# A change to a kernel

A Trainium2 kernel in raw Bass. Each change is traced through the code before it is run; then its result is given, and at the end why.

## The inputs

From the reference program:

~~~python
D_MODEL = 1024
BATCH = 1
SEQ = 512
DEPTH = 1
DEC_BATCH = 1
DEC_SEQ = 1024
PAST_LEN = 128
D_RNN = 1280
N_LRU_BLOCKS = 8
LRU_BLOCK = D_RNN // N_LRU_BLOCKS
LRU_C = 8.0
LRU_CONV_W = 4
LRU_CONV_PAD = (2, 1)
HEAD_DIM = 128
N_HEADS = D_MODEL // HEAD_DIM
N_KV_HEADS = 2
GROUP = N_HEADS // N_KV_HEADS
WINDOW = 128
BLOCK = 128
N_BUCKETS = 32
MAX_DISTANCE = 128
Q_DIM = N_HEADS * HEAD_DIM
KV_DIM = N_KV_HEADS * HEAD_DIM
D_FF = 3 * D_MODEL
FFN_CONV_W = 3
FFN_CONV_PAD = (1, 1)
ALPHA = (2.0 * DEPTH) ** 0.25
BETA = (8.0 * DEPTH) ** -0.25
LN_EPS = 1e-5
NEG_INF = -1e30
SPLIT_SIZES = (D_RNN, D_RNN, Q_DIM, KV_DIM, KV_DIM, D_MODEL, D_MODEL)
SPLIT_IDX = tuple(sum(SPLIT_SIZES[:i + 1]) for i in range(len(SPLIT_SIZES) - 1))
D_IN = sum(SPLIT_SIZES)
V_OFF = 2 * D_RNN + Q_DIM + KV_DIM
kernel_name = "hybrid_rglru_swa_encoder"
~~~

The reference program's inputs, by name, type and shape:

~~~text
x_prompt: float32 [1, 512, 1024]
x_sample: float32 [1, 1024, 1024]
rel_table: float32 [32, 8]
w_in: float32 [1, 1024, 6144]
b_in: float32 [1, 6144]
w_lru_conv: float32 [1, 4, 1280]
b_lru_conv: float32 [1, 1280]
w_rg_a: float32 [1, 2, 8, 160, 160]
b_rg_a: float32 [1, 2, 8, 160]
w_rg_x: float32 [1, 2, 8, 160, 160]
b_rg_x: float32 [1, 2, 8, 160]
lru_lambda: float32 [1, 2, 1280]
w_lru_out: float32 [1, 1280, 1024]
attn_sink: float32 [1, 8]
w_attn_out: float32 [1, 1024, 1024]
w_o: float32 [1, 1024, 1024]
b_o: float32 [1, 1024]
ln1_g: float32 [1, 1024]
ln1_b: float32 [1, 1024]
w_up: float32 [1, 1024, 6144]
b_up: float32 [1, 6144]
w_ffn_conv: float32 [1, 3, 6144]
b_ffn_conv: float32 [1, 6144]
w_down: float32 [1, 3072, 1024]
b_down: float32 [1, 1024]
ln2_g: float32 [1, 1024]
ln2_b: float32 [1, 1024]
~~~

## The kernel

This version passes the check below. Parts that the changes do not touch are left out, as marked.

~~~python
import math
from contextlib import ExitStack, contextmanager
import numpy as np
import concourse.bass as bass
from concourse import mybir
F32 = mybir.dt.float32
F32R = mybir.dt.float32r
ALU = mybir.AluOpType
ACT = mybir.ActivationFunctionType
P = 128
D_MODEL = 1024
KD = D_MODEL // P
D_RNN = 1280
BLOCKS = 8
BLOCK_CH = D_RNN // BLOCKS
REST = BLOCK_CH - P
HALF = P // REST
RT = BLOCKS + BLOCKS // HALF
HEADS = 8
KV = 2
GROUP = HEADS // KV
D_FF = 3 * D_MODEL
FT = D_FF // P
FG = 4
NG = FT // FG
CH = 512
SLAB = RT * P
GATEW = BLOCK_CH * 4
BAND = 3 * P
# ... lines 30 to 36 left out
TMAX = max(SEQS)
COLS = {}
# ... lines 39 to 43 left out
    COLS[_name] = _at
    _at += _n
NCOLS = _at
# ... lines 47 to 54 left out
QKV_GROUP = ((0, 1, 2, 3, 1, 0), (0, 1, 0, 1, 0, 1))
TURN_BANK = (0, 4)
# ... lines 57 to 66 left out
SLOT = UP_SLOT + DOWN_SLOT
def slot_user(n):
    return next(back for back in range(1, 13) if SLOT[(n - back) % 12] == SLOT[n])
def first_slab(q, phase):
    return q * SLABS_SEQ + FIRST[phase]
# ... lines 72 to 93 left out
def build(nc, A, out):
    ctx = ExitStack()
    with ctx:
        base = 16512
        spot = [base]
        def place(name, shape, dtype=F32, at=None):
            size = int(np.prod(shape[1:])) * 4
            if at is None:
                at = spot[0]
                spot[0] = at + (size + 127) // 128 * 128
                assert spot[0] <= 229344, (name, spot[0])
            return nc.alloc_sbuf_tensor_at(name, shape, dtype, offset=at)
        def part(start):
            spot[0] = start
        cols = place("cols", [P, NCOLS])
        ident = place("ident", [P, P])
        small = place("small", [P, 240])
# ... lines 111 to 116 left out
        at_x = spot[0]
        wide = [place(f"X{n}", [P, KD, TMAX], F32R) for n in "HL"]
        turn = spot[0]
        decay_p = small[:, 0:2 * RT]
# ... lines 121 to 126 stand in the diff
        x_in1 = place("x_in1", [P, KD, SEQS[1]])
        part(at_x + 32 * 1024)
        narrow_yr = [place(f"YR{n}1", [P, RT - BLOCKS, SEQS[1]], F32R) for n in "HL"]
        part(at_x + 44 * 1024)
        lanes = [place(f"W{i}", [P, 2, SLAB], F32R) for i in (5, 6)]
        part(turn + 64 * 1024)
# ... lines 133 to 139 stand in the diff
        u_stack = place("u_stack", [96, TMAX], F32R)
        at_sig = spot[0]
        sig = [place(f"sig{i}", [P, TMAX]) for i in range(4)]
        tau = [[place(f"tau{n}{i}", [P, TMAX]) for i in range(2)] for n in range(2)]
# ... lines 144 to 146 left out
        ur = [place("ur0", [P, TMAX])]
        ur_head = place("ur_head", [P, TMAX], F32R)
        ur_tail = place("ur_tail", [P, TMAX], F32R)
        gelu_gr = place("gelu_gr", [P, TMAX])
# ... lines 151 to 165 left out
        bias = place("bias", [P, GROUP, BAND])
# ... lines 167 to 191 left out
        HH = place("HH", [P, FG, TMAX], F32R)
        HL = place("HL", [P, FG, TMAX], F32R)
# ... lines 194 to 223 left out
        ps = ctx.enter_context(nc.psum_tensor("ps", [P, 8, CH], F32))
# ... lines 225 to 256 left out
        slab_done = sem("slab_done")
        cols_in = sem("cols_in")
        consts_in = sem("consts_in")
        consts_ready = sem("consts_ready")
# ... lines 261 to 272 left out
        pads_clear = of_each("pads_clear")
        proj_evac = of_each("proj_evac")
        gate_full = of_each("gate_full")
        gate_evac = of_each("gate_evac")
        raw_read = of_each("raw_read")
        u_split = of_each("u_split")
        stack_moved = of_each("stack_moved")
        rest_moved = of_each("rest_moved")
        conv_begun = of_each("conv_begun")
        input_gated = of_each("input_gated")
        decay_done = of_each("decay_done")
        q_ready = of_each("q_ready")
        root_done = of_each("root_done")
        scan_done = of_each("scan_done")
        y_ready = of_each("y_ready")
        y_stored = of_each("y_stored")
# ... lines 289 to 340 left out
        def col(name, i=0):
            c = COLS[name] + i
            return cols[:, bass.ds(c, 1)]
        class Order:
            def __init__(self, eng, s):
                self.eng, self.sem, self.count, self.turns = eng, s, 0, 0
            def __call__(self, ins):
                self.count += 1
                ins.then_inc(self.sem, 1)
                self.eng.wait_ge(self.sem, self.turns + self.count)
# ... lines 351 to 359 left out
        def end_phase(eng, number, wait=True):
            eng.drain().then_inc(phase_end, 1)
            if wait:
                eng.wait_ge(phase_end, 3 * number)
# ... lines 364 to 367 left out
        def side(buf, jj, T):
            at = (jj % 2) * T if is_short(T) else 0
# ... lines 370 to 374 left out
        REST_TILE = HALF
        order_lru = [("u", 0, REST_TILE), ("u", 0, 0), ("u", 0, 1),
                     ("gates", 0, 0), ("g", 0, 0), ("u", 0, 2), ("g", 0, REST_TILE),
                     ("gates", 0, 1), ("g", 0, 1), ("u", 0, 3),
                     ("gates", 0, 2), ("g", 0, 2), ("u", 1, 0),
                     ("gates", 0, 3), ("u", 1, REST_TILE), ("g", 0, 3), ("u", 1, 1),
                     ("gates", 1, 0), ("g", 1, 0), ("u", 1, 2),
                     ("gates", 1, 1), ("g", 1, 1), ("u", 1, 3),
# ... lines 383 to 390 stand in the diff
            at = slab_at[("gates", h, jj)] + 1
            out = []
            while at < len(order_lru) and order_lru[at][0] != "gates":
                out.append(order_lru[at])
                at += 1
            return out
        phases = ["lru", "attn", "mlp"]
# ... lines 398 to 401 left out
        def gate_banks(T):
            return 4 if is_short(T) else 2
        def gate_bank(i, T):
            return 4 + i % 4 if is_short(T) else 4 + 2 * (i % 2)
        def stack_rests(eng, q, T, h, jj):
            eng.wait_ge(u_split[q], channel_at[(h, REST_TILE)] + 1)
            rows = slice(REST * jj, REST * (jj + 1))
            for n, src in enumerate((ur_head, ur_tail, ur_head)):
                eng.dma_start(u_stack[REST * n:REST * (n + 1), 0:T].bitcast(F32), src[rows, 0:T].bitcast(F32)).then_inc(stack_moved[q], 16)
        def move_rest_gates(eng, q, T, h, jj):
            eng.wait_ge(gate_evac[q], 5 * (HALF * h + jj + 1) + gate_banks(T))
            for m in range(4):
                eng.dma_start(sigr[m][REST * jj:REST * (jj + 1), 0:T],
                              sig_rest[REST * m:REST * (m + 1), 0:T]).then_inc(rest_moved[q], 16)
# ... lines 416 to 419 left out
        def store_y(eng, q, T, h, jj):
            tile, number = feature_tile(h, jj), 5 * h + jj
            eng.wait_ge(y_ready[q], number + 2)
            eng.dma_start(yh_dram[q][tile, :, :], tau[number % 2][1][:, 0:T]).then_inc(y_stored[q], 16)
            eng.dma_start(yl_dram[q][tile, :, :], tau[number % 2][0][:, 0:T]).then_inc(y_stored[q], 16)
        with nc.Block() as block:
            @block.sync
            def _(sp):
                def load(s, slot, src, width=D_MODEL):
                    sp.wait_ge(split_done, s + 1)
                    sp.dma_start(raw[slot][:, 0:width], src).then_inc(raw_in[slot], 16)
                def save(s, slot, width=D_MODEL):
                    sp.wait_ge(split_done, s + 3)
                    sp.dma_start(w_split[s, :, :, 0:width], slabs[0][slot][:, :, 0:width].bitcast(F32)).then_inc(
                        w_saved[slot] if slot < 5 else wo_saved, 16)
                def fetch(free, s, slot, width=D_MODEL):
                    sp.wait_ge(slab_done, free)
# ... lines 437 to 445 stand in the diff
                    if kind == "gates" and jj:
                        moves_of_block(0, T, h, jj - 1)
                    if kind == "gates":
                        load(n, n % 2, A["w_gate"][HALF * h + jj, :, :], GATEW)
                        sp.dma_start(gs_raw[:, :], A["w_gate_rest"][HALF * h + jj, :, :]).then_inc(stack_in, 16)
                    else:
                        load(n, n % 2, A["w_" + kind][feature_tile(h, jj), :, :])
                    if n == 2:
                        sp.wait_ge(x_landed[KD // 2 - 1], 16)
                    if n >= 2:
                        save(n - 2, n % 2, width_of[n - 2])
                        if order_lru[n - 2][0] == "gates":
                            blk = HALF * order_lru[n - 2][1] + order_lru[n - 2][2]
                            sp.dma_start(gs_dram[blk, :, :], gs[:, :].bitcast(F32)).then_inc(gs_saved, 16)
# ... lines 460 to 464 left out
                def two_at_a_time(phase, array, width, width_ahead, between=lambda: None):
                    s0 = first_slab(0, phase)
                    for k in range(2):
                        load(s0 + k, k, array[k, :, :], width)
                        save(s0 + k - 2, k, width_ahead)
                        if phase == "attn" and order_lru[s0 + k - 2][0] == "gates":
                            sp.dma_start(gs_dram[blk, :, :], gs[:, :].bitcast(F32)).then_inc(gs_saved, 16)
# ... lines 472 to 476 left out
                def load_y(q, T):
                    sp.wait_ge(y_stored[q], 32 * (RT + 1))
                    sp.wait_ge(slab_done, first_slab(q, "y_lru") + 2)
                    for i in range(BLOCKS // 2):
                        for dst, src in zip(X[q], (yh_dram, yl_dram)):
                            for k in (2 * i, 2 * i + 1):
                                sp.dma_start(dst[:, k, 0:T].bitcast(F32), src[q][k, :, :]).then_inc(y_in[i][q], 16)
                    if q:
                        for dst, src in zip(YR[q], (yh_dram, yl_dram)):
                            sp.dma_start(dst[:, :, 0:T].bitcast(F32), src[q][BLOCKS:RT, :, :].rearrange("k p t -> p k t")).then_inc(y_in[4][q], 16)
# ... lines 487 to 556 left out
            def _(pool):
# ... lines 558 to 577 left out
                if True:
                    q, T = 0, SEQS[0]
                    s0 = first_slab(q, "lru")
                    gate = 0
                    for n, (kind, h, jj) in enumerate(order_lru):
                        ins = split(s0 + n, n % 2, 16 * ((s0 + n) // 2 + 1), GATEW if kind == "gates" else D_MODEL,
                                    use(0, "lru", n) - 1)
                        if kind == "gates":
                            order(ins)
                            gate += 1
                            ins = split_stack(16 * (BLOCKS * q + gate))
# ... lines 589 to 637 left out
                for k in range(KD):
                    x_q, head, tail = (z[:, k, 0:T] for z in (x_in[q], *X[q]))
                    pool.wait_ge(x_head_done, KD * q + k + 1)
                    pool.tensor_tensor(tail, x_q, head.bitcast(F32), ALU.subtract).then_inc(x_split, 1)
# ... lines 642 to 647 left out
            def _(pe):
                pe.sem_inc(slab_done, 2)
                def bank(group, c):
                    return ps[:, 2 * group + c, :]
                def product(group, T, nk, lhs, rhs, ready=None, part=None):
                    last = None
                    for k in part or range(nk):
                        if ready:
                            ready(k)
                        for n, (wl, xl) in enumerate(((0, 0), (0, 1), (1, 0))):
                            for c in chunks(T):
                                last = nc.tensor.matmul(bank(group, c), lhs(wl, k), rhs(xl, k, c),
                                                        start=(k == 0 and n == 0), stop=(k == nk - 1 and n == 2))
                    return last
                def slab_in(q, phase, n, g=0):
                    if q == 0:
                        pe.wait_ge(split_done, first_slab(q, phase) + 12 * g + n + 3)
# ... lines 665 to 670 left out
                def project(group, T, phase, n, nk=KD, rhs=x_rhs, ready=None, g=0):
                    slab_in(q, phase, n, g)
                    product(group, T, nk, slab_lhs(slot_of(q, phase, n)), rhs, ready).then_inc(slab_done, 1)
                for q, T in enumerate(SEQS):
# ... lines 675 to 681 stand in the diff
                        blk = HALF * h + jj
                        slab_in(q, "lru", n)
                        if q:
                            pe.wait_ge(stack_in, 16 * (BLOCKS + blk + 1))
                        pe.wait_ge(u_split[q], channel_at[(h, jj)] + 1)
# ... lines 687 to 689 left out
                        for m in range(5):
                            first = gate_bank(5 * blk + m, T)
                            pe.wait_ge(gate_evac[q], 5 * blk + m + 1)
# ... lines 693 to 698 left out
                            for c in chunks(T):
                                last = nc.tensor.matmul(ps[:, first + c, :], gs[:, m * P:(m + 1) * P],
                                                        u_stack[:, c * CH:(c + 1) * CH], start=False, stop=True)
                            last.then_inc(gate_full[q] if m < 4 else slab_done, 1)
                    for e in order_lru[AHEAD if q else 0:]:
                        if e[0] == "gates":
                            gates(e[1], e[2])
                        elif e == order_lru[0]:
                            proj(e, lambda k: pe.wait_ge(x_split, KD * q + k + 1))
                        else:
                            proj(e)
                        if q == 0 and e == order_lru[1]:
                            pe.wait_ge(consts_in, 48)
# ... lines 712 to 718 stand in the diff
                    end_phase(pe, end_of(q, "lru"), wait=False)
                    if q:
                        pe.wait_ge(cleared, 1)
                        pe.drain()
                    s0 = first_slab(q, "attn")
                    nb = T // P
                    per_block = 2 // len(chunks(T))
                    for kv in range(KV):
                        def turn_values():
# ... lines 728 to 730 left out
                            for t in range(nb):
                                last = nc.tensor.transpose(ps[:, TURN_BANK[kv] + t // 4, (t % 4) * P:(t % 4 + 1) * P],
                                                           qkv[0][:, t * P:(t + 1) * P], ident[:, :])
                            last.then_inc(v_turned[q], 1)
# ... lines 735 to 754 left out
                        def scores(n, heads):
                            lo, hi = max(0, n - 1), min(nb, n + 2)
                            blk = kv * nb + n
                            for hd in heads:
# ... lines 759 to 763 left out
                                for i, (a, b) in enumerate(((QH, KH), (QH, KL), (QL, KH))):
                                    last = nc.tensor.matmul(ps[:, hd % 2, 0:(hi - lo) * P], a[:, hd, n * P:(n + 1) * P],
                                                            b[:, lo * P:hi * P], start=(i == 0), stop=(i == 2))
                                last.then_inc(scores_full[q], 1)
                        def mixture_gates(n, side):
# ... lines 769 to 776 left out
                            for k in range(KD):
                                for i, (wl, xl) in enumerate(((0, 0), (0, 1), (1, 0))):
                                    last = nc.tensor.matmul(ps[:, 2 + side, :],
# ... lines 780 to 784 left out
                        def turn(n):
# ... lines 786 to 792 left out
                            for i in range(hi - lo):
                                if n:
                                    pe.wait_ge(pt_split[q], before)
                                for hd in range(GROUP):
                                    last = nc.tensor.transpose(ps[:, 4 + i, hd * P:(hd + 1) * P],
                                                               probs[blk % 2][:, hd, i * P:(i + 1) * P], ident[:, :])
                                last.then_inc(probs_turned[q], 1)
                        def mix_values(n):
# ... lines 801 to 805 left out
                            for i in range(hi - lo):
                                pe.wait_ge(pt_split[q], before + i + 1)
                                for j, (a, b) in enumerate(((VH, PTH), (VH, PTL), (VL, PTH))):
                                    last = nc.tensor.matmul(ps[:, 7, :], a[:, lo + i, :], b[:, i, :],
# ... lines 810 to 850 left out
                    TH = T // 2
                    def pair_of(tt):
                        return (tt + 2) % 4
                    def mixed_out(tt, k):
                        pair = pair_of(tt)
                        for n, (wl, xl) in enumerate(((0, 0), (0, 1), (1, 0))):
                            for f in range(2):
                                last = nc.tensor.matmul(ps[:, 2 * pair + f, :], X[q][xl][:, k, tt * P:(tt + 1) * P],
# ... lines 859 to 861 left out
                    def turn_back(side, k):
# ... lines 863 to 865 left out
                        for t in range(nt // 2):
                            last = nc.tensor.transpose(ps[:, 4 + 2 * side + k % 2, t * P:(t + 1) * P],
                                                       acc[:, side * nt // 2 + t, k * P:(k + 1) * P], ident[:, :])
                        last.then_inc(back[q], 1)
                    for k in range(KD):
                        slab_in(q, "w_o", k)
                        pe.wait_ge(mix_split[q], k + 3)
                        for tt in range(nt // 2):
                            if k == 0 and tt >= 2:
                                pe.wait_ge(prod_taken[q], 2 * KD + tt - 1)
                            last = mixed_out(tt, k)
                            if k == KD - 1:
                                last.then_inc(mixed_full[q], 1)
                    for tt in range(nt // 2, nt):
# ... lines 880 to 884 left out
                        for k in range(KD):
                            last = mixed_out(tt, k)
# ... lines 887 to 901 left out
                    def up_half(n, side):
                        at = side * TH
                        dst = ps[:, 2 * n + at // CH, at % CH:at % CH + TH]
                        slab_in(q, "mlp", n)
                        turns = BACK_AT[1] if n == 1 and side == 0 else ()
                        for k in range(KD):
# ... lines 908 to 912 left out
                            for i, (wl, xl) in enumerate(((0, 0), (0, 1), (1, 0))):
                                last = nc.tensor.matmul(dst, half(q, SLOT[n], wl)[:, k * P:(k + 1) * P],
# ... lines 915 to 917 left out
                    def down_part(g, tt, kk):
# ... lines 919 to 921 left out
                        for n, (wl, xl) in enumerate(((0, 0), (0, 1), (1, 0))):
                            for f in range(2):
                                last = nc.tensor.matmul(ps[:, 2 * pair + f, :], (HH, HL)[xl][:, kk, tt * P:(tt + 1) * P],
# ... lines 925 to 927 left out
                    def down(g, first):
                        for kk in range(FG):
                            for tt in range(first):
# ... lines 931 to 935 left out
                                last = down_part(g, tt, kk)
# ... lines 937 to 940 left out
                        for tt in range(first, nt):
# ... lines 942 to 945 left out
                            for kk in range(FG):
                                last = down_part(g, tt, kk)
                                if tt == nt - 1:
                                    last.then_inc(slab_done, 1)
                                elif kk == FG - 1:
                                    last.then_inc(down_full[q], 1)
# ... lines 952 to 955 left out
                    up_half(0, 1).then_inc(slab_done, 1)
                    up_half(1, 1).then_inc(slab_done, 1)
# ... lines 958 to 976 left out
            def _(act):
                order = Order(act, act_step)
                A1 = nc.scalar.activation
                def psum(group, T):
                    return ps[:, 2 * group:2 * group + T // CH, :].rearrange("p a b -> p (a b)")
# ... lines 982 to 988 left out
                def head_of_x(q, k):
                    act.wait_ge(x_landed[k // 2], 16 * (q + 1))
                    A1(X[q][0][:, k, 0:SEQS[q]], x_in[q][:, k, 0:SEQS[q]], ACT.Copy).then_inc(x_head_done, 1)
                load_x(0, 0, 2)
                act.dma_start(cols[:, :], A["cols"]).then_inc(cols_in, 16)
                load_x(0, 2)
                act.dma_start(onehot[:, :], A["onehot"]).then_inc(consts_in, 16)
# ... lines 996 to 1008 stand in the diff
                        A1(rel_row[:, :], ps[0:HEADS, 7, :], ACT.Copy).then_inc(rel_evac, 1)
                        act.wait_ge(rel_evac, 1)
                        act.dma_start(rel_rows[:, :], rel_row[:, :]).then_inc(rel_saved, 16)
                    def repeat_rows():
                        act.dma_start(rel_dram[:, :, :], bass.AP(rel_rows.tensor, 0, [[RELW, HEADS], [0, P], [1, RELW]])).then_inc(rel_stored, 16)
                    s0 = first_slab(q, "lru")
                    def take_projection(e, dst, func, b):
                        n = proj_at[e]
                        act.wait_ge(slab_done, s0 + slab_at[e] + 3)
# ... lines 1018 to 1034 stand in the diff
                            act.wait_ge(y_ready[q], last + 2)
                        take_projection(("g", h, jj), gelu_gr[:, 0:T] if jj == REST_TILE else side(gelu_g, jj, T),
                                        ACT.Gelu_apprx_tanh, col("b_g", feature_tile(h, jj)))
                    def take(kind, h, jj):
                        take_channels(h, jj) if kind == "u" else take_gelu(h, jj)
                    def decays(h, jj, r):
                        n, tile = 5 * h + jj, feature_tile(h, jj)
                        for d in range(2):
                            act.wait_ge(y_stored[q], 32 * n)
                            A1(tau[n % 2][d][:, 0:T], r[d], ACT.Tanh, scale=decay_n[:, bass.ds(d * RT + tile, 1)]).then_inc(decay_done[q], 1)
                        for d in range(2):
                            act.wait_ge(decay_done[q], 6 * n + d + 1)
                            A1(r[d], r[d], ACT.Exp, scale=decay_p[:, bass.ds(d * RT + tile, 1)]).then_inc(decay_done[q], 1)
                        for d in range(2):
                            act.wait_ge(decay_done[q], 6 * n + d + 3)
                            if d and jj < REST_TILE and not is_short(T):
                                act.wait_ge(rest_moved[q], 64 * (HALF * h + jj + 2))
                            A1(square(d, T), r[d], ACT.Square).then_inc(decay_done[q], 1)
                    def roots(h, jj):
                        n = 5 * h + jj
                        for d in range(2):
                            act.wait_ge(q_ready[q], 2 * n + d + 1)
                            A1(tau[n % 2][d][:, 0:T], tau[n % 2][d][:, 0:T], ACT.Sqrt).then_inc(root_done[q], 1)
                    take("u", 0, REST_TILE)
                    take("u", 0, 0)
                    stack_rests(act, q, T, 0, 0)
                    if q == 0:
                        make_constants()
# ... lines 1063 to 1069 stand in the diff
                            last = side_user(h, jj, T)
                            for m in range(4):
                                act.wait_ge(gate_full[q], 4 * blk + m + 1)
                                if last is not None:
                                    act.wait_ge(scan_done[q], 2 * last + 4)
                                A1(side(sig[m], jj, T), gate_psum(5 * blk + m, T), ACT.Sigmoid,
                                   bias=col("b_gate", 8 * m + blk)).then_inc(gate_evac[q], 1)
# ... lines 1077 to 1089 stand in the diff
                            if jj == HALF - 1:
                                store_y(act, q, T, h, jj - 1)
                            if h and jj == 0:
                                store_y(act, q, T, 0, REST_TILE)
                            if h == 0 and jj == HALF - 1:
                                take("u", 1, REST_TILE)
                            roots(h, jj)
# ... lines 1097 to 1102 left out
                        act.wait_ge(rest_moved[q], 64 * (HALF * h + HALF + 1))
# ... lines 1104 to 1109 left out
                    def evict(kv, n):
                        g = 6 * kv + n
                        act.wait_ge(slab_done, first_slab(q, "attn") + KV_AT[kv] + n + 3)
# ... lines 1113 to 1117 left out
                        src = psum(QKV_GROUP[kv][n], T)
                        if n >= 2:
                            A1(qkv[g % 2][:, 0:T], src, ACT.Identity, scale=SCALE,
                               bias=q_bias[:, GROUP * kv + n - 2:GROUP * kv + n - 1]).then_inc(qkv_evac[q], 1)
                        else:
                            A1(qkv[g % 2][:, 0:T], src, ACT.Identity,
                               bias=col("b_qkv", 10 - 2 * n + kv)).then_inc(qkv_evac[q], 1)
# ... lines 1125 to 1127 left out
                    act.wait_ge(raw_read[q], RT)
                    act.wait_ge(input_gated[q], RT - 1)
# ... lines 1130 to 1137 left out
                    def mix_gate(m, slab, src):
                        act.wait_ge(slab_done, slab + 3)
                        if m >= 2:
                            act.wait_ge(mix_stored[m % 2][q], 16 * (m // 2))
                        A1(mix_out[m % 2][:, 0:T], src, ACT.Identity, bias=col("b_mix", m)).then_inc(mix_taken[q], 1)
# ... lines 1143 to 1147 left out
                    for kv in range(KV):
# ... lines 1149 to 1161 left out
                        def exps(n):
# ... lines 1163 to 1166 left out
                            for hd in range(GROUP):
                                A1(probs[blk % 2][:, hd, 0:(hi - lo) * P], probs[blk % 2][:, hd, 0:(hi - lo) * P], ACT.Exp,
                                   bias=stat[:, 4 + hd:5 + hd], accum_out=stat[:, 8 + hd:9 + hd]).then_inc(act_step, 1)
# ... lines 1170 to 1244 left out
                    TH = T // 2
                    def load_x_tok(tt):
                        act.dma_start(x_tok[tt % 4], A[f"x{q}"][tt * P:(tt + 1) * P, :]).then_inc(x_tok_in[tt % 4][q], 16)
                    for tt in range(4):
                        if tt % 2 == 0:
                            act.wait_ge(slab_done, s0 + 1 + tt // 2)
# ... lines 1251 to 1254 left out
                    def normalise_token_tile(tt):
                        stat = ln_stat(tt % 4)
                        act.wait_ge(norm_ready[q], tt + 1)
                        A1(acc[:, tt, :], acc[:, tt, :], ACT.Identity, scale=stat[:, 3:4],
                           bias=stat[:, 4:5]).then_inc(normed[q], 1)
                    def take_back(half):
                        for k in range(KD):
# ... lines 1262 to 1265 left out
                            A1(x1[g % 2][:, 0:TH], ps[:, 4 + 2 * half + k % 2, 0:TH], ACT.Identity, scale=col("ln1_g", k),
                               bias=col("ln1_b", k)).then_inc(x1_made[q], 1)
                    for tt in range(nt):
# ... lines 1269 to 1273 left out
                        A1(ln_stat(tt % 4)[:, 2:3], ln_stat(tt % 4)[:, 1:2], ACT.Sqrt).then_inc(std_ready[q], 1)
                        normalise_token_tile(tt)
                    if q == 0:
                        act.wait_ge(wo_saved, 16 * 6)
                    for dst, name in ((g1_row, "ln1_g"), (b1_row, "ln1_b"), (down_row, "b_down")):
# ... lines 1279 to 1285 stand in the diff
                                act.wait_ge(slab_done, s0 + 12 * g + 2 * n + k + 3)
                                act.wait_ge(conv_done[q], 2 * FG * g + 2 * n + k + 1)
                                A1(dst[:, 1:T + 1], psum(k, T), ACT.Identity,
                                   bias=col("b_up", FT * k + FG * g + n)).then_inc(up_evac[q], 1)
                            act.wait_ge(conv_done[q], 2 * FG * g + 2 * n + 4)
                            A1(g_conv[:, 0:T], g_conv[:, 0:T], ACT.Gelu_apprx_tanh).then_inc(gelu_done[q], 1)
# ... lines 1292 to 1302 left out
                    for tt in range(nt):
# ... lines 1304 to 1306 left out
                        A1(stat[:, 2:3], stat[:, 4:5], ACT.Sqrt, scale=1.0 / D_MODEL, bias=eps).then_inc(std2[q], 1)
# ... lines 1308 to 1318 left out
            def _(dve):
                order = Order(dve, dve_step)
                V = nc.vector
                def psum(group, T):
                    return ps[:, 2 * group:2 * group + T // CH, :].rearrange("p a b -> p (a b)")
# ... lines 1324 to 1334 stand in the diff
                    order(V.tensor_tensor(s, s, e, ALU.mult))
                    order(V.tensor_tensor(s2, s, s, ALU.mult))
                    terms = 9
                    order(V.tensor_scalar(t0, s2, 1.0 / (2 * terms + 1), None, ALU.mult))
                    for k in range(terms - 1, 0, -1):
                        order(V.scalar_tensor_tensor(out=t0, in0=t0, scalar=1.0 / (2 * k + 1), in1=s2, op0=ALU.add, op1=ALU.mult))
                    order(V.scalar_tensor_tensor(out=t0, in0=t0, scalar=1.0, in1=s, op0=ALU.add, op1=ALU.mult))
                    order(V.tensor_scalar(t0, t0, -2.0, None, ALU.mult))
# ... lines 1343 to 1349 stand in the diff
                                         ALU.subtract), x_split, KD * q + k + 1)
                for q, T in enumerate(SEQS):
                    for s, n in ((scan_done, 2), (y_ready, 1)):
                        dve.sem_inc(s[q], n)
                    if q == 0:
                        for k in range(KD):
                            tail_of_x(0, k)
# ... lines 1357 to 1371 stand in the diff
                                tell(ins, raw_read[q], number + 1)
                    def split_channels(h, jj):
                        src, head, tail = (ur[h], ur_head, ur_tail) if jj == REST_TILE else (u[jj % 2], u_head, u_tail)
                        order(V.tensor_copy(head[:, 0:T], src[:, 0:T]))
                        tell(V.tensor_tensor(tail[:, 0:T], src[:, 0:T], head[:, 0:T].bitcast(F32), ALU.subtract),
                             u_split[q], channel_at[(h, jj)] + 1)
                    def decay_steps(h, jj, r, i, chan):
                        n = 5 * h + jj
                        order(V.tensor_tensor(i[0], i[0], chan[:, 0:T], ALU.mult))
                        tell(V.tensor_tensor(i[1], i[1], chan[:, 0:T], ALU.mult), input_gated[q], n + 1)
                        for d in range(2):
                            dve.wait_ge(decay_done[q], 6 * n + 5 + d)
# ... lines 1384 to 1390 stand in the diff
                            dve.wait_ge(root_done[q], 2 * n + d + 1)
                            order(V.tensor_tensor(i[d], i[d], tau_j[d], ALU.mult))
# ... lines 1393 to 1405 stand in the diff
                    convolve(0, 0)
                    split_channels(0, 0)
                    convolve(0, 1)
                    for h in range(2):
                        for jj in range(HALF):
                            blk = HALF * h + jj
                            if blk < BLOCKS - 1 and blk != HALF:
                                dve.wait_ge(slab_done, s0 + slab_at[("gates", h, jj)] + 3)
                                split_channels((blk + 1) // HALF, (blk + 1) % HALF)
                            dve.wait_ge(gate_evac[q], 5 * blk + 5 + gate_banks(T) - 1)
                            r_i = [side(z, jj, T) for z in sig]
                            decay_steps(h, jj, r_i[0:2], r_i[2:4], u[jj % 2])
                            if blk == HALF - 1:
                                convolve(1, REST_TILE)
                                split_channels(1, REST_TILE)
                            recur(h, jj, r_i[0:2], r_i[2:4], side(gelu_g, jj, T))
                            if jj < HALF - 1 and blk + 2 < BLOCKS:
                                convolve((blk + 2) // HALF, (blk + 2) % HALF)
                        dve.wait_ge(rest_moved[q], 64 * (HALF * h + HALF + 1))
                        r_i = [z[:, 0:T] for z in sigr]
# ... lines 1426 to 1434 stand in the diff
                        dve.drain()
                    for s, n in ((prod_taken, 2), (mix_split, 2), (conv_done, 2), (down_added, 1)):
                        dve.sem_inc(s[q], n)
                    nb = T // P
                    for kv in range(KV):
                        def split_values():
# ... lines 1441 to 1444 left out
                            tell(V.tensor_tensor(vl, vps, vh.bitcast(F32), ALU.subtract), v_split[q], kv + 1)
                        if kv == 0:
                            split_values()
                            dve.wait_ge(y_stored[q], 32 * (RT + 1))
# ... lines 1449 to 1478 left out
                        def normalise(n):
# ... lines 1480 to 1486 left out
                            for hd in range(GROUP):
                                ins = V.tensor_scalar(probs[blk % 2][:, hd, 0:w], probs[blk % 2][:, hd, 0:w],
# ... lines 1489 to 1549 left out
                    TH = T // 2
# ... lines 1551 to 1554 left out
                    def add_residual(tt):
                        if tt < nt - 1:
                            dve.wait_ge(mixed_full[q], tt + 1)
                        else:
                            dve.wait_ge(slab_done, s0 + KD + 2)
# ... lines 1560 to 1568 left out
                    def split_back(half):
                        at = slice(half * TH, (half + 1) * TH)
                        for k in range(KD):
# ... lines 1572 to 1574 left out
                            tell(V.tensor_tensor(X[q][1][:, k, at], x1[g % 2][:, 0:TH], X[q][0][:, k, at].bitcast(F32), ALU.subtract),
# ... lines 1576 to 1579 left out
                    for tt in range(nt):
                        if tt >= nt // 2 and tt + 2 < nt and nt > 4:
                            for t in (2 * (tt - nt // 2) + 4, 2 * (tt - nt // 2) + 5):
                                prepare(t)
                        if tt == nt - 1:
                            split_back(0)
# ... lines 1586 to 1592 stand in the diff
                        for at in (0, T + 1):
                            n_clear += 1
                            tell(V.memset(buf[:, at:at + 1], 0.0), pads_clear[q], n_clear)
                    def pair(g, n):
                        for k, (src, dst) in enumerate(((v_raw, v_conv), (g_raw, g_conv))):
                            tile = FT * k + FG * g + n
                            dve.wait_ge(up_evac[q], 2 * FG * g + 2 * n + k + 3)
                            order(V.tensor_scalar(dst[:, 0:T], src[:, 0:T], col("fconv_w", tile), col("fconv_b", tile),
                                                  ALU.mult, ALU.add))
                            order(V.scalar_tensor_tensor(out=dst[:, 0:T], in0=src[:, 1:T + 1], scalar=col("fconv_w", 2 * FT + tile),
# ... lines 1603 to 1608 left out
                        if n == 0:
                            dve.wait_ge(slab_done, s0 + 12 * g + 2)
# ... lines 1611 to 1613 left out
                    def wait_down(g, tt):
                        if tt < nt - 1:
                            dve.wait_ge(down_full[q], (nt - 1) * g + tt + 1)
                        else:
                            dve.wait_ge(slab_done, s0 + 12 * g + 14)
# ... lines 1619 to 1678 left out
def kernel(**inputs):
# ... lines 1680 to 1691 left out
    gates = np.concatenate([a["w_rg_a"][0], a["w_rg_x"][0]])
# ... lines 1693 to 1711 left out
        "b_u": per_feature(tiles(b_in[:D_RNN])), "b_g": per_feature(tiles(b_in[D_RNN:q0])),
        "conv_b": per_feature(tiles(a["b_lru_conv"][0])), "conv_w": per_feature(tiles(a["w_lru_conv"][0])),
        "lam": per_feature(tiles(a["lru_lambda"][0])),
# ... lines 1715 to 1743 left out
~~~

## The check

Each version is built for the chip and then run in the instruction-level simulator with its race detector on. The run must end, and the outputs must be finite and agree with the reference within bounds. A version can fail by a data race, a semaphore race, a deadlock, NaN or inf, wrong values, a read of memory that it has not written, or a refusal by the build. The simulator fills memory that was never written with NaN and refuses most reads of bytes that still belong to an earlier tile. The race detector takes semaphore waits and drains, with what follows from them, as order. Queue order serves between TensorE's matmuls and transposes, except in the row-tile case below; on another engine it does not order a compute instruction's write after an earlier compute instruction's read, whatever the distance. It also counts as data races, when nothing orders them, two engines on one PSUM bank and 32-partition quadrant, reads included; two matmuls from different row tiles of one tiling mode into one bank and quadrant; and two Pool instructions in which different Q7 cores both read or both write the same 16 partitions, the cores being counted from each operand's start partition. A wait on an engine's compute instruction covers its earlier compute instructions. Most reads of SBUF or PSUM bytes last written under another tensor's name are refused, padding included.

## Change 1, to the kernel above

~~~diff
--- before.py
+++ after.py
@@ -121,6 +121,9 @@
         decay_n = small[:, 2 * RT:4 * RT]
         q_bias = small[:, 4 * RT:4 * RT + HEADS]
         sm = 4 * RT + HEADS
+        conv_c = small[:, 113:113 + RT]
+        edge_l = small[:, 113 + RT:113 + 3 * RT]
+        edge_r = small[:, 113 + 3 * RT:113 + 4 * RT]
         lam_t = [small[:, 160 + 2 * RT * i:160 + 2 * RT * (i + 1)] for i in range(4)]
         part(at_x)
         narrow = [place(f"X{n}1", [P, KD, SEQS[1]], F32R) for n in "HL"]
@@ -133,7 +136,6 @@
         x_in = [place("x_in", [P, KD, TMAX]), x_in1]
         X = [wide, narrow]
         part(turn)
-        u_raw = place("u_raw", [P, TMAX + 4])
         u = [place(f"u{i}", [P, TMAX]) for i in range(2)]
         u_head = place("u_head", [P, TMAX], F32R)
         u_tail = place("u_tail", [P, TMAX], F32R)
@@ -383,8 +385,17 @@
                      ("gates", 1, 2), ("g", 1, 2), ("g", 1, REST_TILE),
                      ("gates", 1, 3), ("g", 1, 3)]
         slab_at = {e: i for i, e in enumerate(order_lru)}
-        proj_at = {e: i for i, e in enumerate([e for e in order_lru if e[0] != "gates"])}
+        proj_order = [e for e in order_lru if e[0] != "gates"]
+        proj_at = {e: i for i, e in enumerate(proj_order)}
+        gelu_at = {e: i for i, e in enumerate([e for e in order_lru if e[0] == "g"])}
         channel_at = {e[1:]: i for i, e in enumerate([e for e in order_lru if e[0] == "u"])}
+        def group_free(eng, q, p):
+            if p >= 2:
+                last = proj_order[p - 2]
+                if last[0] == "u":
+                    eng.wait_ge(raw_read[q], channel_at[last[1:]] + 1)
+                else:
+                    eng.wait_ge(proj_evac[q], gelu_at[last] + 1)
         def feature_tile(h, jj):
             return BLOCKS + h if jj == REST_TILE else HALF * h + jj
         def behind_gates(h, jj):
@@ -437,9 +448,12 @@
                     sp.dma_start(slabs[1][slot][:, :, 0:width].bitcast(F32), w_split[s, :, :, 0:width]).then_inc(w_landed[slot], 16)
                 def moves_of_block(q, T, h, jj):
                     if jj == 0:
-                        sp.wait_ge(y_ready[q], 5 * h + 1)
+                        stack_rests(sp, q, T, h, jj + 1)
+                        if h:
+                            sp.wait_ge(scan_done[q], 2 * REST_TILE + 4)
                     move_rest_gates(sp, q, T, h, jj)
-                    stack_rests(sp, q, T, h, jj + 1)
+                    if jj:
+                        stack_rests(sp, q, T, h, jj + 1)
                 T = SEQS[0]
                 width_of = [GATEW if e[0] == "gates" else D_MODEL for e in order_lru]
                 for n, (kind, h, jj) in enumerate(order_lru):
@@ -675,7 +689,7 @@
                     s0 = first_slab(q, "lru")
                     def proj(e, ready=None):
                         p, n = proj_at[e], slab_at[e]
-                        pe.wait_ge(proj_evac[q], p + 1)
+                        group_free(pe, q, p)
                         project(p % 2, T, "lru", n, ready=ready)
                     def gates(h, jj):
                         n = slab_at[("gates", h, jj)]
@@ -712,7 +726,7 @@
                             nc.tensor.matmul(ps[0:HEADS, 7, :], rel_tab[:, :], onehot[:, :], start=True, stop=True).then_inc(rel_mm, 1)
                     for m in range(EARLY):
                         if m < 2:
-                            pe.wait_ge(proj_evac[q], 20 + m + 1)
+                            group_free(pe, q, 20 + m)
                         else:
                             pe.wait_ge(gate_evac[q], 41 if m == 2 else 40 + gate_banks(T) - 1 if is_short(T) else 42)
                         project(m, T, "attn", m)
@@ -996,13 +1010,13 @@
                 act.dma_start(rel_tab[:, :], A["rel_tab"]).then_inc(consts_in, 16)
                 act.dma_start(ident[:, :], A["ident"]).then_inc(consts_in, 16)
                 for q, T in enumerate(SEQS):
-                    for s, n in ((proj_evac, 2), (gate_evac, gate_banks(T)), (rest_moved, 64), (y_stored, 32)):
+                    for s, n in ((gate_evac, gate_banks(T)), (rest_moved, 64), (y_stored, 32)):
                         act.sem_inc(s[q], n)
                     if q == 0:
                         for k in range(KD):
                             head_of_x(0, k)
                         act.wait_ge(cols_in, 16)
-                        act.wait_ge(consts_ready, 1)
+                        act.wait_ge(consts_ready, 2)
                         A1(lam_t[1], lam_t[0], ACT.Exp, scale=-1.0).then_inc(exp_lam, 1)
                     def make_constants():
                         act.wait_ge(rel_mm, 1)
@@ -1018,17 +1032,12 @@
                         A1(dst, psum(n % 2, T), func, bias=b).then_inc(proj_evac[q], 1)
                     def take_channels(h, jj):
                         e, k = ("u", h, jj), HALF * h + jj
-                        tile, number = feature_tile(h, jj), channel_at[(h, jj)]
-                        if number:
-                            act.wait_ge(raw_read[q], number)
-                        take_projection(e, u_raw[:, 2:T + 2], ACT.Identity, col("b_u", tile))
-                        act.wait_ge(proj_evac[q], proj_at[e] + 3)
-                        if number == 0:
-                            act.wait_ge(pads_clear[q], 2)
+                        tile = feature_tile(h, jj)
+                        act.wait_ge(slab_done, s0 + slab_at[e] + 3)
                         if jj < REST_TILE and k >= 2:
                             act.wait_ge(input_gated[q], 5 * ((k - 2) // HALF) + (k - 2) % HALF + 1)
-                        A1((ur[h] if jj == REST_TILE else u[jj % 2])[:, 0:T], u_raw[:, 0:T], ACT.Identity, scale=col("conv_w", tile),
-                           bias=col("conv_b", tile)).then_inc(conv_begun[q], 1)
+                        A1((ur[h] if jj == REST_TILE else u[jj % 2])[:, 0:T], psum(proj_at[e] % 2, T), ACT.Identity,
+                           scale=col("conv_w", 2 * RT + tile), bias=conv_c[:, tile:tile + 1]).then_inc(conv_begun[q], 1)
                     def take_gelu(h, jj):
                         last = 5 * (h - 1) + HALF if jj == REST_TILE else side_user(h, jj, T)
                         if last is not None and last >= 0:
@@ -1063,7 +1072,7 @@
                     take("u", 0, 1)
                     if q == 0:
                         act.wait_ge(rel_saved, 16)
-                        act.wait_ge(consts_ready, 2)
+                        act.wait_ge(consts_ready, 3)
                     for h in range(2):
                         for jj in range(HALF):
                             blk = HALF * h + jj
@@ -1077,13 +1086,12 @@
                             act.wait_ge(slab_done, s0 + slab_at[("gates", h, jj)] + 3)
                             act.wait_ge(rest_moved[q], 64 * (blk + 1))
                             if h and jj == 0:
-                                act.wait_ge(q_ready[q], 2 * REST_TILE + 2)
+                                roots(0, REST_TILE)
                             A1(sig_rest[:, 0:T], gate_psum(5 * blk + 4, T), ACT.Sigmoid,
                                bias=col("b_gate_rest", blk)).then_inc(gate_evac[q], 1)
                             if jj == HALF - 1:
                                 move_rest_gates(act, q, T, h, jj)
                             if h and jj == 0:
-                                roots(0, REST_TILE)
                                 store_y(act, q, T, 0, HALF - 1)
                             act.wait_ge(gate_evac[q], 5 * blk + 2 + gate_banks(T))
                             decays(h, jj, [side(r, jj, T) for r in sig[0:2]])
@@ -1279,7 +1287,7 @@
                         act.dma_start(dst[:, :], A[name].partition_broadcast(P)).then_inc(rows_in[q], 16)
                     take_back(1)
                     s0 = first_slab(q, "mlp")
-                    act.wait_ge(pads_clear[q], 6)
+                    act.wait_ge(pads_clear[q], 4)
                     with act.Fori(0, NG) as g:
                         for n in range(FG):
                             for k, dst in enumerate((v_raw, g_raw)):
@@ -1324,11 +1332,23 @@
                 def tell(ins, s, value):
                     ins.then_inc(s, 1)
                     dve.wait_ge(s, value)
+                def convolution_constants():
+                    b_u = cols[:, COLS["b_u"]:COLS["b_u"] + RT]
+                    w = [cols[:, COLS["conv_w"] + RT * k:COLS["conv_w"] + RT * (k + 1)] for k in range(4)]
+                    left = edge_l.rearrange("p (n two) -> p n two", two=2)
+                    order(V.tensor_tensor(left[:, :, 1], w[0], b_u, ALU.mult))
+                    order(V.tensor_tensor(left[:, :, 0], w[1], b_u, ALU.mult))
+                    order(V.tensor_tensor(left[:, :, 0], left[:, :, 0], left[:, :, 1], ALU.add))
+                    order(V.tensor_tensor(edge_r, w[3], b_u, ALU.mult))
+                    order(V.tensor_tensor(conv_c, w[2], b_u, ALU.mult))
+                    order(V.tensor_tensor(conv_c, conv_c, edge_r, ALU.add))
+                    order(V.tensor_tensor(conv_c, conv_c, left[:, :, 0], ALU.add))
+                    tell(V.tensor_tensor(conv_c, conv_c, cols[:, COLS["conv_b"]:COLS["conv_b"] + RT], ALU.add), consts_ready, 1)
                 def log_sigmoid_of_lambda():
                     lam = cols[:, COLS["lam"]:COLS["lam"] + 2 * RT]
                     t0, e, s, s2 = lam_t
                     order(V.tensor_scalar(t0, lam, -1.0, None, ALU.mult))
-                    tell(V.tensor_tensor(t0, t0, lam, ALU.max), consts_ready, 1)
+                    tell(V.tensor_tensor(t0, t0, lam, ALU.max), consts_ready, 2)
                     dve.wait_ge(exp_lam, 1)
                     order(V.tensor_scalar(s, e, 2.0, None, ALU.add))
                     order(V.reciprocal(s, s))
@@ -1343,7 +1363,7 @@
                     order(V.scalar_tensor_tensor(out=t0, in0=lam, scalar=0.0, in1=t0, op0=ALU.min, op1=ALU.add))
                     order(V.tensor_scalar(decay_p, t0, 8.0, None, ALU.mult))
                     order(V.tensor_scalar(q_bias, cols[:, COLS["b_qkv"]:COLS["b_qkv"] + HEADS], SCALE, None, ALU.mult))
-                    tell(V.tensor_scalar(decay_n, t0, -8.0, None, ALU.mult), consts_ready, 2)
+                    tell(V.tensor_scalar(decay_n, t0, -8.0, None, ALU.mult), consts_ready, 3)
                 def tail_of_x(q, k):
                     dve.wait_ge(x_head_done, KD * q + k + 1)
                     tell(V.tensor_tensor(X[q][1][:, k, 0:SEQS[q]], x_in[q][:, k, 0:SEQS[q]], X[q][0][:, k, 0:SEQS[q]].bitcast(F32),
@@ -1357,15 +1377,17 @@
                         dve.wait_ge(cols_in, 16)
                         order(V.memset(eps, EPS))
                     s0 = first_slab(q, "lru")
-                    tell(V.memset(u_raw[:, 0:2], 0.0), pads_clear[q], 1)
-                    tell(V.memset(u_raw[:, T + 2:T + 4], 0.0), pads_clear[q], 2)
                     def convolve(h, jj):
                         number, tile = channel_at[(h, jj)], feature_tile(h, jj)
                         dst = ur[h] if jj == REST_TILE else u[jj % 2]
+                        src = psum(proj_at[("u", h, jj)] % 2, T)
                         dve.wait_ge(conv_begun[q], number + 1)
-                        for k in range(1, 4):
-                            ins = V.scalar_tensor_tensor(out=dst[:, 0:T], in0=u_raw[:, k:k + T], scalar=col("conv_w", RT * k + tile),
-                                                         in1=dst[:, 0:T], op0=ALU.mult, op1=ALU.add)
+                        order(V.tensor_tensor(dst[:, 0:2], dst[:, 0:2], edge_l[:, 2 * tile:2 * tile + 2], ALU.subtract))
+                        order(V.tensor_tensor(dst[:, T - 1:T], dst[:, T - 1:T], edge_r[:, tile:tile + 1], ALU.subtract))
+                        for k, to, at in ((1, slice(1, T), slice(0, T - 1)), (0, slice(2, T), slice(0, T - 2)),
+                                          (3, slice(0, T - 1), slice(1, T))):
+                            ins = V.scalar_tensor_tensor(out=dst[:, to], in0=src[:, at], scalar=col("conv_w", RT * k + tile),
+                                                         in1=dst[:, to], op0=ALU.mult, op1=ALU.add)
                             if k < 3:
                                 order(ins)
                             else:
@@ -1384,7 +1406,7 @@
                             tau_d = tau[n % 2][d][:, 0:T]
                             tell(V.scalar_tensor_tensor(out=tau_d, in0=square(d, T), scalar=1.0, in1=tau_d, op0=ALU.add, op1=ALU.mult),
                                  q_ready[q], 2 * n + d + 1)
-                    def recur(h, jj, r, i, gate):
+                    def recur(h, jj, r, i, gate, between=lambda: None):
                         n = 5 * h + jj
                         tau_j = [t[:, 0:T] for t in tau[n % 2]]
                         for d in range(2):
@@ -1393,13 +1415,18 @@
                             o, a, b = (z if d == 0 else z[:, ::-1] for z in (tau_j[d], r[d], i[d]))
                             tell(V.tensor_tensor_scan(o, a, b, 0.0, ALU.mult, ALU.add), scan_done[q], 2 * n + d + 3)
                         order(V.tensor_tensor(tau_j[0], tau_j[0], tau_j[1], ALU.add))
-                        dve.wait_ge(proj_evac[q], proj_at[("g", h, jj)] + 3)
+                        between()
+                        dve.wait_ge(proj_evac[q], gelu_at[("g", h, jj)] + 1)
                         order(V.tensor_tensor(tau_j[0], tau_j[0], gate, ALU.mult))
                         dve.wait_ge(y_stored[q], 32 * (n + 1))
                         order(V.tensor_copy(tau_j[1].bitcast(F32R), tau_j[0]))
                         tell(V.tensor_tensor(tau_j[0].bitcast(F32R), tau_j[0], tau_j[1], ALU.subtract),
                              y_ready[q], n + 2)
+                    def split_next():
+                        dve.wait_ge(slab_done, s0 + slab_at[("gates", 1, 0)] + 3)
+                        split_channels(1, 1)
                     if q == 0:
+                        convolution_constants()
                         log_sigmoid_of_lambda()
                     convolve(0, REST_TILE)
                     split_channels(0, REST_TILE)
@@ -1426,9 +1453,7 @@
                         decay_steps(h, REST_TILE, r_i[0:2], r_i[2:4], ur[h])
                         if h == 0:
                             convolve(1, 1)
-                            dve.wait_ge(slab_done, s0 + slab_at[("gates", 1, 0)] + 3)
-                            split_channels(1, 1)
-                        recur(h, REST_TILE, r_i[0:2], r_i[2:4], gelu_gr[:, 0:T])
+                        recur(h, REST_TILE, r_i[0:2], r_i[2:4], gelu_gr[:, 0:T], split_next if h == 0 else (lambda: None))
                     end_phase(dve, end_of(q, "lru"))
                     if q:
                         dve.wait_ge(cleared, 1)
@@ -1586,7 +1611,7 @@
                         add_residual(tt)
                     split_back(1)
                     s0 = first_slab(q, "mlp")
-                    n_clear = 2
+                    n_clear = 0
                     if q == 0:
                         dve.wait_ge(wo_saved, 16 * 6)
                     for buf in (v_raw, g_raw):
~~~

### Trace

1. The diff, hunk by hunk.
   - New `conv_c`, `edge_l` and `edge_r` in `small`.
   - `u_raw` is removed.
   - `gelu_at` and `group_free` are added.
   - `moves_of_block` on SP is reordered: `stack_rests`, `scan_done`, `move_rest_gates`, buffer `u_stack`.
   - PE `proj` and the first two EARLY projections wait through `group_free`, PSUM banks 0 to 3.
   - `proj_evac` loses its initial 2, and `consts_ready` is renumbered.
   - `take_channels` reads PSUM straight into `u`/`ur`.
   - `roots(0, REST_TILE)` is placed before the `sig_rest` write.
   - The `pads_clear` counts drop by 2.
   - `convolution_constants` is added, and `convolve` reads PSUM.
   - `recur` gains `between`, and `split_next` is moved into it.

2. Columns of `small`. RT = 8 + 2 = 10. `decay_p` takes 0:20, `decay_n` 20:40, `q_bias` 40:48. `conv_c` is 113:123, `edge_l` 123:143, `edge_r` 143:153, and `lam_t` starts at 160. The visible ranges are disjoint. The views built from `sm` are in left-out lines. Removing `u_raw` shrinks the space used after `turn`.

3. Are the convolution constants right? The old code put raw data at column 2 and used `u_raw[:, k:k+T]`, so tap k reads t+k-2. With the bias folded out, the interior needs b_u(w0+w1+w2+w3) + conv_b, and `conv_c` sums w2, w3, then `left[...,0]` = w1+w0, then conv_b. At t=0 taps 0 and 1 are absent: subtract (w0+w1)b. At t=1 subtract w0 b. At T-1 subtract w3 b. The edge arrays match. The slices also match: k=1 writes 1:T from 0:T-1, k=0 writes 2:T from 0:T-2, k=3 writes 0:T-1 from 1:T. The last of the loop is k=3, which takes the `tell`. The values agree.

4. Operand legality and bank access. `scalar_tensor_tensor` has one PSUM tensor input and one SBUF input; the PSUM page of the Trainium skill allows a VectorE instruction at most one tensor input from PSUM, so it is legal. ACT reads the bank after `slab_done`, and DVE reads after `conv_begun >= number+1`, so the two reads are ordered. `conv_c` reaches ACT through `consts_ready >= 2`, above the tell at 1.

5. Can PE overwrite a bank that is still read? The projection order is u0R, u00, u01, g00, u02, g0R, g01, u03, g02, u10, u1R, g03, u11, g10, u12, g11, u13, g12, g1R, g13, which is 20 entries. p=2 waits `raw_read >= 1`. p=6 waits for u02, `raw_read >= 4`. p=21 waits `gelu_at` of g13 + 1 = 10. `proj_evac` now counts only gelus and starts at 0, so these values are exact.

6. Could PE and DVE wait in a circle? g01 (p=6) waits for conv(0,2), which follows recur(0,0); that needs g00 (p=3), which waits for conv(0,0), done before. u10 (p=9) waits for conv(0,3), after recur(0,1), which needs g01 (p=6). g03 (p=11) waits for conv(1,0), issued in block 2. u11 (p=12) waits for conv(1,R), issued in block 3 before recur(0,3). gates(1,0) then waits for `u_split` of (1,0), done in block 3. `split_next` waits for gates(1,0), and nothing it needs lies behind itself. No cycle appears in the printed order.

7. The SP reorder. For jj = 0 the new text is `stack_rests(sp, q, T, h, jj + 1)`, then the optional `scan_done`, then `move_rest_gates`. `stack_rests` holds one wait: `eng.wait_ge(u_split[q], channel_at[(h, REST_TILE)] + 1)`. It then issues three DMAs into `u_stack`. Before the change, `move_rest_gates` ran first, with `gate_evac >= 5 * (HALF*h + jj + 1) + gate_banks(T)`. For block 0 at two gate banks that is 7: all five gate groups evacuated, so every matmul of gates(0,0) had read `u_stack`. That wait now stands behind the DMA.

8. Does another SP wait cover gates(0,0)? Slab order: 0 u0R, 1 u00, 2 u01, 3 gates00, 4 g00, 5 u02, 6 g0R, 7 gates01. The call for block 0 comes at n=7, ahead of load(7). The newest printed waits are those of n=6: load(6) needs `split_done >= 7` and save(4) needs 7. PE takes slab n at n+3, so 7 means that slab 4 is split. Slabs alternate slots n%2, so splitting slab 4 calls for slab 2 to be finished, not slab 3. The body of `use` and lines 460 to 464 are left out; the printed alternation does not imply gates00.

9. Does the `u_split` wait help? `channel_at[(0,R)]` is 0, so it asks for 1: the rest tile is split. PE gates(0,0) needs `u_split` at `channel_at[(0,0)] + 1` = 2, later. So SP can write rows 0 to 95 of `u_stack` while PE runs `matmul(..., gs, u_stack...)` of block 0. The ACT queue's own `stack_rests(act, q, T, 0, 0)` writes the same bytes, and SP waits on no `stack_moved`. The Trainium skill's DMA page states that DMAs through the same engine are not ordered and only the completion semaphore orders them, so the write pair also stands open.

10. Same place at h=1. The call sits at n=20 (gates11), after n=19 waited `split_done >= 20`, which is slab 17 split and slab 15 done. gates10 is slab 17 itself, so its read of `u_stack` is again uncovered. For jj = 1 and 2 the old order remains and the `gate_evac` wait precedes the DMA, so those close.

11. Remaining places. The MLP's `pads_clear >= 4` matches two buffers times two edges from `n_clear = 0`. For `sigr`, the h=1 move waits `scan_done >= 2*4+4` = 12, which is both scans of n=4 (values 2n+3 and 2n+4), covering their reads. `roots(0, REST_TILE)` before `sig_rest` waits for `q_ready` 9 and 10, the same threshold as the removed wait of 10.

12. Weighing. The PSUM convolution, the edge terms and the renumbered counts hold. The early `stack_rests` loses the only printed order between PE's reads of `u_stack` for block 0 and the DMA that refills it, and between the two refills. A race detector based on waits would be expected to report it on any schedule. Wrong values could follow, but the race should be met first. The remaining doubt is an unseen wait on SP or Pool that covers gates(h,0).

Verdict before the run: it fails with a data race (chance of passing: 14 in 100).

### Result

The version failed with a data race.

~~~text
RaceCondition: Single-core race (core 0)
WRITE(u_stack_72) without proper synchronization with prior op READ(u_stack_72) which is PE instruction #168, but this WRITE is only synchronized with PE instructions through #145. The current op is SDMA packets on HWDGE queue of SP (qSPDynamicHW) engines 0,1,2,3,4,5,6,7,8,9,10,11,12,13,14,15 (#14 on engine 0).
Prior Instruction I-2345 :  PE Matmult out=[dt.float32@ps_set+2048:[[4096, 128], [1, 512]]] in=[dt.float32r@u_stack_72_set:[[1024, 96], [1, 512]], dt.float32r@gs_57_set+256:[[640, 96], [1, 128]]] start_tensor_calc=False stop_tensor_calc=True tile_size=(128, 128) tile_position=(0, 0) 
Current Instruction I-203 :  SP DMACopy wait:S[u_split_0]>=1 out=[dt.float32@u_stack_72_set:[[1024, 32], [1, 1024]]] in=[dt.float32@ur_head_85_set+32768:[[1024, 32], [1, 1024]]] queue=qSPDynamicHW mode=Copy oob_is_err=True cce_op=AluOpType.bypass single_packet=False ant_dge_precooked=False  update:S[stack_moved_0]+=16
~~~

## Trying a fix

Steps 7 to 10 found this: moving `stack_rests` ahead of `move_rest_gates` leaves the SP DMA, printed with only `u_split_0 >= 1`, unordered after PE matmul #168, which reads `u_stack`; PE is covered through #145 only. A repair needs the end of gates(h, 0), told by `slab_done`.

~~~diff
--- before.py
+++ after.py
@@ -449,4 +449,5 @@
                 def moves_of_block(q, T, h, jj):
                     if jj == 0:
+                        sp.wait_ge(slab_done, first_slab(q, "lru") + slab_at[("gates", h, jj)] + 3)
                         stack_rests(sp, q, T, h, jj + 1)
                         if h:
~~~

The last matmul of gates(h, 0) raises `slab_done` to its slab number plus 3: 6 for block 0 and 20 for block 4. PE took the previous `stack_moved` count before it, so the earlier refill should be ordered too. The wait asks less than the `gate_evac` wait that stood first before the change, so a new circle is unlikely. Left-out calls for the second sequence and a fault hidden in the PSUM convolution remain the risks. Chance of passing: 83 in 100.

The patched version passed the check.

The pass confirms that the added `slab_done` wait cures the fault, though the patched version was not run on a chip. It adds no more order than the readers need, since all five gate groups read `u_stack`. It keeps the refill ahead of `move_rest_gates`. In the forecast, "stood first" is false: `sp.wait_ge(y_ready[q], 5 * h + 1)` did. Its `stack_moved` argument guesses at left-out lines.

## Why change 1 failed

The rule comes from the check, and the Trainium skill's overview also calls unsynced concurrent access a real hazard: a DMA that refills a buffer has to be ordered after the buffer's previous readers. Before the change, the `gate_evac` wait inside `move_rest_gates` gave that order. A chip could be harmed: any of the groups m = 0 to 4 of block 0 could take block 1's rest channels. No chip run shows it.

The trace in hindsight. The verdict of a data race was right. Steps 7 to 9 decided it: the displaced `gate_evac` wait, the slabs known to be finished when n = 7, and a `u_split` threshold of 1 against the 2 that PE needs.

Step 8 rested partly on left-out lines (`use` and the lines after the saves). The result settles that doubt, since no hidden wait covered block 0's gates.

Step 9's second fault, the two refills writing the same bytes, is not in the message and stays likely. In the patched version the wait for slab 3 would cover it if the left-out gate lines wait on `stack_moved`. Step 10's h = 1 case was not run as a separate failure; the patched version waits there for 20.

To carry over. When a change moves a DMA refill ahead of another helper on the same queue, list the waits inside that helper and check whether one of them was the refill's only order after the previous readers of the buffer.
